# A change to a kernel

A Trainium2 kernel in raw Bass for eight cores. Each change is traced through the code before it is run; then its result is given, and at the end why.

## The inputs

From the reference program:

~~~python
D_MODEL = 1024
BATCH = 1
SEQ = 512
DEPTH = 2
DEC_BATCH = 8
DEC_SEQ = 4
PAST_LEN = 4096
PAGE_SIZE = 128
N_EVEN = (DEPTH + 1) // 2
N_ODD = DEPTH // 2
D_A = D_MODEL // 2
CONV_W = 31
D_B = D_MODEL // 2
POOL_WINDOWS = (2, 4, 8, 16)
N_POOL_GROUPS = len(POOL_WINDOWS)
POOL_G = D_B // N_POOL_GROUPS
MAX_WIN = max(POOL_WINDOWS)
D_C = D_MODEL
H_C = 8
DH_C = D_C // H_C
CHUNK = 128
D_FF = 4 * D_MODEL
N_MOD = 6
EPS = 1e-6
kernel_name = "hybrid_conv_pool_gmlp_decoder_step"
_drawn_inputs = setup_inputs
def setup_inputs(seed: int = 0) -> dict:
    key = jax.random.key(seed)
    ks = iter(jax.random.split(key, 40))
    f32 = jnp.float32
    nrm = lambda shape, s: jax.random.normal(next(ks), shape, f32) * s
    gain = lambda shape: 1.0 + nrm(shape, 0.1)
    return {
        "x_prompt": nrm((BATCH, SEQ, D_MODEL), 1.0),
        "x_sample": nrm((DEC_BATCH, DEC_SEQ, D_MODEL), 1.0),
        "c_prompt": nrm((BATCH, D_MODEL), 1.0),
        "c_sample": nrm((DEC_BATCH, D_MODEL), 1.0),
        "state_conv": nrm((N_EVEN, DEC_BATCH, CONV_W - 1, D_A), 0.5),
        "state_pool": nrm((N_EVEN, DEC_BATCH, MAX_WIN - 1, D_B), 1.0),
        "w_ada": nrm((DEPTH, D_MODEL, N_MOD * D_MODEL), 0.5 * D_MODEL ** -0.5),
        "b_ada": nrm((DEPTH, N_MOD * D_MODEL), 0.1),
        "g_mix": gain((DEPTH, D_MODEL)),
        "g_ffn": gain((DEPTH, D_MODEL)),
        "w_in_ab": nrm((N_EVEN, D_MODEL, 2 * D_A + D_B), D_MODEL ** -0.5),
        "w_dw": nrm((N_EVEN, CONV_W, D_A), CONV_W ** -0.5),
        "b_dw": nrm((N_EVEN, D_A), 0.02),
        "g_conv_ln": gain((N_EVEN, D_A)),
        "b_conv_ln": nrm((N_EVEN, D_A), 0.02),
        "w_pool": nrm((N_EVEN, N_POOL_GROUPS, POOL_G, POOL_G), POOL_G ** -0.5),
        "s_pool": gain((N_EVEN, D_B)),
        "w_out_ab": nrm((N_EVEN, D_A + D_B, D_MODEL), (D_A + D_B) ** -0.5),
        "w_in_c": nrm((N_ODD, D_MODEL, 2 * D_C), D_MODEL ** -0.5),
        "g_v_ln": gain((N_ODD, D_C)),
        "b_v_ln": nrm((N_ODD, D_C), 0.02),
        "w_spatial": nrm((N_ODD, H_C, CHUNK, CHUNK), CHUNK ** -0.5),
        "b_spatial": gain((N_ODD, H_C, CHUNK)),
        "w_out_c": nrm((N_ODD, D_C, D_MODEL), D_C ** -0.5),
        "w_ffn1": nrm((DEPTH, D_MODEL, D_FF), D_MODEL ** -0.5),
        "w_ffn2": nrm((DEPTH, D_FF, D_MODEL), D_FF ** -0.5),
        "g_final": gain((D_MODEL,)),
    }
def setup_inputs(seed=0):
    import zlib
    import numpy as np
    out = dict(_drawn_inputs(seed))
    spreads = {}
    factors = {'b_dw': 8.0, 'g_conv_ln': 3.177, 'b_conv_ln': 23.103, 'b_v_ln': 2.96, 's_pool': 2.822}
    for name, (base, spread) in spreads.items():
        noise = np.random.default_rng([zlib.crc32(name.encode()), seed]).standard_normal(out[name].shape)
        drawn = base * np.exp(spread * noise) if base else spread * noise
        out[name] = __import__('jax').numpy.asarray(drawn.astype(out[name].dtype))
    for name, factor in factors.items():
        out[name] = (out[name] * factor).astype(out[name].dtype)
    return out
~~~

## The kernel

This version passes the check below. Parts that the changes do not touch are left out, as marked.

~~~python
from contextlib import ExitStack
import numpy as np
import concourse.bass as bass
from concourse import mybir
ALU = mybir.AluOpType
ACT = mybir.ActivationFunctionType
F32 = mybir.dt.float32
F32R = mybir.dt.float32r
CORES = 8
P = 128
D = 1024
KT = D // P
# ... lines 13 to 17 left out
DA = D // 2
AT = DA // P
TAPS = 31
HIST = TAPS - 1
PHIST = 15
WINDOWS = (2, 4, 8, 16)
REACH = max(WINDOWS)
FF = 4 * D
QUARTERS = FF // D
HEADS = 8
EPS = 1e-6
NMOD = 6
SH1, SC1, GT1, SH2, SC2, GT2 = range(NMOD)
KINDS = {SH1: 0, SC1: 1, SH2: 2, SC2: 3}
HALO = 32
# ... lines 33 to 35 left out
USED = SECOND + SEQ_S
GROUPS = 4
GW = D // GROUPS
BANK = 512
# ... lines 40 to 44 left out
DVE_TILES = AT - 2
POOL_TILE, ACT_TILE = AT - 2, AT - 1
POOL_DIAGS, ACT_DIAGS = 2 * D // P, 8
CONV_STEPS = DVE_TILES * TAPS + 1
OUT_AB_ORDER = (2, 3, 0, 1)
# ... lines 50 to 52 left out
V_WDW = V_BDW + AT
V_GCLN = V_WDW + TAPS * AT
V_BCLN, V_SPOOL = V_GCLN + AT, V_GCLN + 2 * AT
V_ALL = V_SPOOL + AT
C_IDENT, C_SEL = 0, P
C_BAND = 2 * P
C_BAND_HALO = C_BAND + AT * P
C_MASK, C_MASK_HALO = C_BAND_HALO + AT * REACH, C_BAND_HALO + AT * REACH + 1
C_BS = C_MASK_HALO + 1
C_ALL = C_BS + HEADS
# ... lines 63 to 67 left out
        instruction.then_inc(self.sem, 1)
        self.n += 1
    def after(self):
        self.eng.wait_ge(self.sem, self.n)
def transposed_behind(order):
    return {order.index(("ffn2", layer, q, 0)) - 2: q for layer in (order[0][1],) for q in range(QUARTERS)}
def ffn_order(layer):
    steps = [("ffn1", 0), ("ffn1", 1), ("ffn2", 0), ("ffn1", 2), ("ffn2", 1), ("ffn1", 3), ("ffn2", 2), ("ffn2", 3)]
    return [(name, layer, q, c) for name, q in steps for c in range(4)]
def stream_order():
    def ada(layer, *kinds):
        return [("ada", layer, i, c) for i in kinds for c in range(4)]
    def four(name):
        return [(name, c) for c in range(4)]
    gate1, shift1, ffn0 = ada(1, GT1), ada(1, SH1), ffn_order(0)
    return [*ada(0, SH1, SC1), *four("in_ab"), ("in_pool", 0), ("in_pool", 1), *ada(0, SH2, SC2, GT1),
            *[("out_ab", c) for c in OUT_AB_ORDER], *ada(0, GT2), *shift1[:2], *ffn0[:2], *shift1[2:], *ffn0[2:],
            *ada(1, SC1), *gate1[:2], *four("in_v")[:2], *gate1[2:], *four("in_v")[2:], *four("in_u"), *ada(1, SH2),
            *four("out_c"), *ada(1, SC2), *ada(1, GT2), *ffn_order(1)]
ORDER = stream_order()
BLOCK_OF = {name: n for n, name in enumerate(ORDER)}
SPLITS = [n for n, name in enumerate(ORDER) if name[0] != "ada"]
SPLIT_OF = {ORDER[n]: s for s, n in enumerate(SPLITS)}
BY_BANK = (("out_ab", OUT_AB_ORDER[-1]), ("out_c", 3), *[("ffn2", layer, QUARTERS - 1, 3) for layer in range(2)])
def psum_uses():
# ... lines 93 to 102 stand in the diff
        return [f(0), f(1), *t(0), (("ffn", layer), "Y"), f(2), *t(1), f(3), *t(2), *t(3)]
    uses += ffn(0)
    uses += [("g_v", "F1"), (("ada", 1, SC1), "F0"), ("b_v", "F1"), (("xt", N_ODD, 0), "T0"), (("xt", N_ODD, 1), "T1"),
             ("g_final", "Y"), (("ada", 1, GT1), "F1"),
             ("in_v", "F0"), ("in_u", "F1"), ("spatial", "F0"), (("gate", 1, GT1), "Y"), (("ada", 1, SH2), "F1"),
             (("yt", 0), "T0"), (("yt", 1), "T1"), ("out_c", "Y"),
             (("ada", 1, SC2), "F0"), (("xt", N_FFN1, 0), "T0"), (("xt", N_FFN1, 1), "T1"),
             (("ada", 1, GT2), "F1"), (("gate", 1, GT2), "Y")]
    uses += ffn(1)
    count, of = {}, {}
    for name, region in uses:
        of[name] = (region, count.get(region, 0))
# ... lines 115 to 117 left out
def last_block(name):
    if name == "out_ab":
        return BLOCK_OF[(name, OUT_AB_ORDER[-1])]
    if name in ("in_ab", "in_v", "in_u", "out_c"):
        return BLOCK_OF[(name, 3)]
    if name == "in_ab_halo":
        return BLOCK_OF[("in_ab", 3)]
    if name == "in_pool":
        return BLOCK_OF[("in_pool", 1)]
# ... lines 127 to 133 left out
def full_counts():
    count, of = {}, {}
    for name, (region, _) in USE_OF.items():
# ... lines 137 to 141 left out
PIECES = [(N_X, 0), (N_X, 1), ("mix", "pooled"), ("mix", "convolved"), (N_FFN0, 0), (N_FFN0, 1),
# ... lines 143 to 153 left out
def decoder_step(nc, I, O):
    ctx = ExitStack()
    with ctx:
        def sb(name, shape, dt=F32, where=ctx):
            return where.enter_context(nc.sbuf_tensor(name, shape, dt))
        def sem(name):
            return ctx.enter_context(nc.semaphore(name))
        raw = sb("raw", [P, RING, BLOCK])
# ... lines 162 to 166 left out
        h_hi = sb("h_hi", [P, KT, P], F32R)
        h_lo = sb("h_lo", [P, KT, P], F32R)
# ... lines 169 to 174 left out
        slot = sb("slot", [P, C_ALL])
# ... lines 176 to 184 left out
        with ExitStack() as zone:
            x_halo = sb("x_halo", [HALO, D], where=zone)
            h_halo = sb("h_halo", [P, KT, HALO], where=zone)
            hist = sb("hist", [P, D], where=zone)
            hist_halo = sb("hist_halo", [P, 2, P], where=zone)
# ... lines 190 to 202 left out
        conv_n = acc.rearrange("p j c -> p (j c)")
# ... lines 204 to 228 left out
        sig_ready, tok_ready, a_ready, conv_step = sem("sig_ready"), sem("tok_ready"), sem("a_ready"), sem("conv_step")
# ... lines 230 to 236 left out
        def at(name):
            return region[USE_OF[name][0]]
        def full(eng, name):
            n = last_block(name)
            if n is None:
                eng.wait_ge(psum_full[USE_OF[name][0]], FULL_OF[name])
            else:
                eng.wait_ge(block_used, n + 1)
# ... lines 245 to 248 left out
        def freed(name):
            return psum_free[USE_OF[name][0]]
# ... lines 251 to 254 left out
        def _(sp):
# ... lines 256 to 271 left out
            sp.dma_start(slot[:, C_IDENT:C_IDENT + P], I["slot"][:, C_IDENT:C_IDENT + P]).then_inc(ident_loaded, 16)
# ... lines 273 to 275 left out
            sp.dma_start(slot[:, C_SEL:], I["slot"][:, C_SEL:]).then_inc(slot_loaded, 16)
            sp.wait_ge(zeroed, 2)
            sp.dma_start(hist[0:USED, :], I["hist"]).then_inc(hist_loaded, 16)
            sp.dma_start(hist_halo[:, :, :], I["hist_halo"]).then_inc(hist_loaded, 16)
# ... lines 280 to 286 left out
            for b in range(2):
                sp.wait_ge(out_ready[b], 1)
                cols = slice(b * BANK, (b + 1) * BANK)
                sp.dma_start(O["y"][:, cols], xn[:, cols]).then_inc(y_stored, 16)
# ... lines 291 to 294 left out
        def _(pool):
# ... lines 296 to 299 left out
            g.memset(hist[:, :], 0.0).then_inc(zeroed, 1)
# ... lines 301 to 312 left out
            pool.wait_ge(tok_ready, 4)
            g.dma_start(O["state"][0:USED, :], hist[0:USED, :]).then_inc(state_stored, 16)
            g.dma_start(O["state"][USED:USED + HIST, :], hist[P - HIST:P, :]).then_inc(state_stored, 16)
            g.dma_start(O["state_halo"], hist_halo[:, :, :]).then_inc(state_stored, 16)
# ... lines 317 to 319 left out
        def _(pe):
            def take(name):
                r_name, n = USE_OF[name]
                if n:
                    pe.wait_ge(psum_free[r_name], n)
                return region[r_name]
            def give(name, mm):
                mm.then_inc(psum_full[USE_OF[name][0]], 1)
            def piece_ready(name):
                pe.wait_ge(piece_lo, PIECE_OF[name] + 1)
            def transposes(name, src, rows_in):
                out = take(name)
                for i, ap in enumerate(src):
                    mm = nc.tensor.transpose(out[0:ap.shape[1], 0, i * rows_in:(i + 1) * rows_in], ap,
                                             ident[0:rows_in, 0:rows_in])
                give(name, mm)
# ... lines 336 to 339 left out
            def broadcast(name, i):
                out = take(name)
                for b in range(2):
                    mm = nc.tensor.matmul(out[:, b, :], ones[:, :], rows[:, i, b * BANK:(b + 1) * BANK], start=True, stop=True)
                give(name, mm)
            def ada(layer, i, lo=0, hi=4):
                out = take(("ada", layer, i)) if lo == 0 else at(("ada", layer, i))
                for c in range(lo, hi):
                    n = BLOCK_OF[("ada", layer, i, c)]
                    raw_landed(pe, n)
                    for kk in range(2):
                        k = 2 * c + kk
                        for grp in range(GROUPS):
                            src = kk * D + grp * GW
                            mm = nc.tensor.matmul(out[32 * grp:32 * grp + 32, 0, 0:GW], cT[:, k, :],
                                                  raw[:, n % RING, src:src + GW], start=(k == 0), stop=(k == KT - 1),
                                                  skip_group_check=True)
                    mm.then_inc(block_used, 1)
            def gate(layer, i, n):
                out = take(("gate", layer, i))
                pe.wait_ge(gate_rows_ready, n + 1)
                for grp in (0, 2, 1, 3):
# ... lines 362 to 364 left out
                    mm = nc.tensor.matmul(out[:, grp // 2, grp % 2 * GW:(grp % 2 + 1) * GW], slot[part, C_SEL:C_SEL + P],
                                          gate_rows[part, n % 2, :], start=True, stop=True, skip_group_check=True)
                    if grp == 2:
                        mm.then_inc(gate_half, 1)
                give(("gate", layer, i), mm)
            def product(name, out, k0, act, first, last, signal=True):
                s, by_bank = SPLIT_OF[name], name in BY_BANK
                banks = out.shape[1]
                for half in range(2):
                    parts_ready(pe, s, half)
                    n = (2 * s + half) % HALVES
                    w = (w_hi[:, n, :], w_lo[:, n, :])
                    for piece in range(2):
                        b, kk = (half, piece) if by_bank else (piece, half) if banks == 2 else (0, 2 * half + piece)
                        for i, (a, c) in enumerate(((0, 0), (0, 1), (1, 0))):
                            mm = nc.tensor.matmul(out[:, b, :], act[a][:, k0 + kk, :], w[c][:, piece * BANK:(piece + 1) * BANK],
                                                  start=(first and kk == 0 and i == 0),
                                                  stop=(last and kk == 4 // banks - 1 and i == 2), skip_group_check=True)
                    if half == 0:
                        mm.then_inc(half_used, 1)
                    elif signal:
                        mm.then_inc(block_used, 1)
            def halo_product(name, out, k0, parts, first, last):
                n = BLOCK_OF[name]
                w = raw[:, n % RING, :].rearrange("p (k v g n) -> p k g v n", v=parts, g=GROUPS, n=P)
                kts = w.shape[1]
                for kk in range(kts):
                    for grp in range(GROUPS):
                        mm = nc.tensor.matmul(out[32 * grp:32 * grp + 32, 0:parts * P], h_halo[:, k0 + kk, :], w[:, kk, grp],
                                              start=(first and kk == 0), stop=(last and kk == kts - 1), skip_group_check=True)
                mm.then_inc(block_used, 1)
# ... lines 396 to 401 left out
            def ffn(layer, norm):
                order = ffn_order(layer)
                behind = transposed_behind(order)
                outs = {}
                for n, (name, _, q, c) in enumerate(order):
                    if name == "ffn1":
                        if c == 0:
                            outs[q] = take(("f", layer, q))
                        if q == 0 and c in (0, 2):
                            piece_ready((norm, c // 2))
                        product(order[n], outs[q], 2 * c, (h_hi, h_lo), c == 0, c == 3)
                    else:
                        if q == 0 and c == 0:
                            outs["sum"] = take(("ffn", layer))
                        if c in (0, 2):
                            piece_ready(("ft", layer, q, c // 2))
                        parts = (h_hi, h_lo) if q == QUARTERS - 1 else (ft_hi, ft_lo)
                        product(order[n], outs["sum"], 2 * c, parts, q == 0 and c == 0, q == QUARTERS - 1 and c == 3)
                    if layer == 0 and n == 1:
                        ada(1, SH1, 2, 4)
                    if n in behind:
                        q = behind[n]
                        pe.wait_ge(square_ready, layer * QUARTERS + q + 1)
                        for b in range(2):
                            parts = [r[:, q % 2, k * P:(k + 1) * P] for k in range(4 * b, 4 * b + 4)]
                            transposes(("ft", layer, q, b), parts, P)
            pe.wait_ge(c_silu, 1)
            ada(0, SH1)
            pe.wait_ge(ident_loaded, 16)
            norm_transposes(N_X, xn)
            ada(0, SC1, 0, 2)
            pe.wait_ge(xn_ready, XN_OF[N_HALO] + 1)
            transposes("halo_t", [x_halo[:, k * P:(k + 1) * P] for k in range(KT)], HALO)
            ada(0, SC1, 2, 4)
            out, out_halo = take("in_ab"), take("in_ab_halo")
            for c in range(4):
                if c in (0, 2):
                    piece_ready((N_X, c // 2))
                product(("in_ab", c), out, 2 * c, (h_hi, h_lo), c == 0, c == 3, signal=False)
                if c == 0:
# ... lines 442 to 464 stand in the diff
                    first = HALO - HIST + tap
                    for bank, tile, matrix, n, ready, used in (
                            (0, POOL_TILE, pool_diag, POOL_DIAGS, pool_diag_ready, pool_diag_used),
                            (1, ACT_TILE, diag, ACT_DIAGS, diag_ready, diag_used)):
                        pe.wait_ge(ready, tap + 1)
                        mm = nc.tensor.matmul(conv[:, bank, 0:P], matrix[:, tap % n, :], a_ext[:, tile, first:first + P],
                                              start=(tap == 0), stop=(tap == TAPS - 1), skip_group_check=True)
                        if tap < TAPS - 1:
                            mm.then_inc(used, 1)
# ... lines 474 to 480 stand in the diff
            for i in range(AT):
# ... lines 482 to 507 stand in the diff
            mixer_product(3)
            ada(0, GT2)
            ada(1, SH1, 0, 2)
            norm_transposes(N_FFN0, xn)
            gate(0, GT2, 1)
            ffn(0, N_FFN0)
            pe.wait_ge(const_ready, 3)
            pe.wait_ge(rows_loaded, 16)
            broadcast("g_v", 0)
            ada(1, SC1, 0, 3)
            broadcast("b_v", 1)
            ada(1, SC1, 3, 4)
            norm_transposes(N_ODD, xn)
            broadcast("g_final", 2)
            ada(1, GT1, 0, 2)
            piece_ready((N_ODD, 1))
            projection("in_v", (h_hi, h_lo), lambda: ada(1, GT1, 2, 4))
            projection("in_u", (h_hi, h_lo))
            out = take("spatial")
            pe.wait_ge(ws_masked, 1)
            pe.wait_ge(v_ready, 1)
            for i in range(HEADS):
                mm = nc.tensor.matmul(out[:, i // 4, i % 4 * P:(i % 4 + 1) * P], ws_t[:, i, :], v[:, i * P:(i + 1) * P],
                                      start=True, stop=True, skip_group_check=True)
            give("spatial", mm)
            gate(1, GT1, 2)
            ada(1, SH2, 0, 3)
# ... lines 535 to 537 left out
            ada(1, SH2, 3, 4)
            piece_ready(("yt", 1))
            projection("out_c", (h_hi, h_lo))
            ada(1, SC2)
            ada(1, GT2, 0, 1)
            norm_transposes(N_FFN1, xn)
            ada(1, GT2, 1, 4)
            gate(1, GT2, 3)
            ffn(1, N_FFN1)
        @block.scalar
        def _(act):
            own = Own(act, act_step)
            sc = nc.scalar
            def half_hi(name, half):
                n, s = BLOCK_OF[name], SPLIT_OF[name]
                if s >= 2 and half == 0:
                    act.wait_ge(half_used, s - 1)
                elif s >= 2:
                    act.wait_ge(block_used, SPLITS[s - 2] + 1)
                raw_landed(act, n)
                sc.activation(w_hi[:, (2 * s + half) % HALVES, :], raw[:, n % RING, half * D:(half + 1) * D], ACT.Copy)\
                  .then_inc(hi_ready, 1)
            def weights_hi(name):
                for half in range(2):
                    half_hi(name, half)
            def four_hi(name, lo=0, hi=4):
                for c in range(lo, hi):
                    weights_hi((name, c))
# ... lines 566 to 579 left out
            def made_hi(dst, src, name):
                if name in MADE_OF:
                    act.wait_ge(piece_made, MADE_OF[name] + 1)
                sc.activation(dst, src, ACT.Copy).then_inc(piece_hi, 1)
            def norm_pieces_hi(layer, norm, sh, sc_):
# ... lines 585 to 593 left out
                act.sem_inc(freed(name), 1)
# ... lines 595 to 601 left out
            def copy_out(dst, name, signal=None):
                full(act, name)
                sc.activation(dst, wide(at(name)), ACT.Copy).then_inc(freed(name), 1)
            def ffn_hi(layer, lo, hi):
                for name in ffn_order(layer)[lo:hi]:
                    weights_hi(name)
            def diagonals(lo, hi):
                for tap in range(lo, hi):
                    if tap >= ACT_DIAGS:
                        act.wait_ge(diag_used, tap - ACT_DIAGS + 1)
                    w = V_WDW + tap * AT + ACT_TILE
                    sc.activation(diag[:, tap % ACT_DIAGS, :], ident, ACT.Copy, scale=vec[:, w:w + 1]).then_inc(diag_ready, 1)
            def ffn(layer):
                order = ffn_order(layer)
                behind = transposed_behind(order)
                for n in range(len(order)):
                    if n in behind:
                        q = behind[n]
                        psum_pieces_hi(h_hi if q == QUARTERS - 1 else ft_hi, [("ft", layer, q, b) for b in range(2)])
                    name, _, q, c = order[n]
                    if name == "ffn1" and c == 3:
                        f = ("f", layer, q)
                        full(act, f)
                        if layer or q >= 2:
                            before = (layer, q - 2) if q >= 2 else (layer - 1, q + 2)
                            act.wait_ge(psum_full["T1"], FULL_OF[("ft", *before, 1)])
                        elif q == 0:
                            act.wait_ge(state_stored, 16 * 3)
                        sc.activation(r[:, q % 2, :], wide(at(f)), ACT.Relu).then_inc(relu_ready, 1)
                        act.wait_ge(relu_ready, layer * QUARTERS + q + 1)
                        act.sem_inc(freed(f), 1)
                        sc.activation(r[:, q % 2, :], r[:, q % 2, :], ACT.Square).then_inc(square_ready, 1)
                    if n + AHEAD < len(order):
                        weights_hi(order[n + AHEAD])
            act.wait_ge(c_loaded, 16)
            sc.activation(c_sig[:, :, :], c_rows[:, :, :], ACT.Sigmoid).then_inc(c_sigmoid, 1)
            act.wait_ge(const_ready, 3)
            std(N_X)
            std(N_HALO)
            weights_hi(("in_ab", 0))
# ... lines 642 to 653 stand in the diff
            full(act, "a_halo_t")
            sc.activation(a_ext[:, :, 0:HALO], at("a_halo_t")[:, 0, 0:AT * HALO].rearrange("p (j t) -> p j t", j=AT),
                          ACT.Copy).then_inc(a_ready, 1)
# ... lines 657 to 662 stand in the diff
            act.sem_inc(freed("pool_d"), 1)
            diagonals(ACT_DIAGS, TAPS // 2)
            full(act, "pool_mix")
            for i in range(AT):
                own.step(sc.activation(h[:, AT + i, :], at("pool_mix")[:, 0, i * P:(i + 1) * P], ACT.Copy,
                                       scale=vec[:, V_SPOOL + i:V_SPOOL + i + 1]))
            own.after()
            act.sem_inc(freed("pool_mix"), 1)
# ... lines 671 to 688 stand in the diff
            added_std(0, N_FFN0)
            norm_pieces_hi(0, N_FFN0, SH2, SC2)
            ffn_hi(0, 0, 2)
            copy_out(gates[:, 1, :], ("gate", 0, GT2))
            ffn_hi(0, 2, AHEAD)
            ffn(0)
            copy_out(g_v, "g_v")
            added_std(1, N_ODD)
            copy_out(b_v, "b_v")
            norm_pieces_hi(1, N_ODD, SH1, SC1)
            copy_out(g_final, "g_final")
            four_hi("in_v")
            four_hi("in_u")
            std(N_V)
            full(act, "in_u")
            sc.activation(u[:, :], wide(at("in_u")), ACT.Copy).then_inc(u_ready, 1)
            act.wait_ge(u_ready, 1)
            act.sem_inc(freed("in_u"), 1)
            copy_out(gates[:, 0, :], ("gate", 1, GT1))
            psum_pieces_hi(h_hi, [("yt", 0), ("yt", 1)])
            four_hi("out_c")
            added_std(2, N_FFN1)
            norm_pieces_hi(1, N_FFN1, SH2, SC2)
            ffn_hi(1, 0, 1)
            copy_out(gates[:, 1, :], ("gate", 1, GT2))
# ... lines 714 to 716 left out
            for b in range(2):
                act.wait_ge(x_added, 2 * len(GATED) - 1 + b)
                cols = slice(b * BANK, (b + 1) * BANK)
                own.step(sc.activation(xn[:, cols], x[:, cols], ACT.Square, scale=D ** -0.5, accum_out=squares[b]))
# ... lines 721 to 729 left out
        def _(dve):
            own = Own(dve, dve_step)
            dv = nc.vector
            def half_lo(name, half):
                n, s = BLOCK_OF[name], SPLIT_OF[name]
                dve.wait_ge(hi_ready, 2 * s + half + 1)
                buf = (2 * s + half) % HALVES
                dv.tensor_tensor(w_lo[:, buf, :], raw[:, n % RING, half * D:(half + 1) * D],
                                 w_hi[:, buf, :].bitcast(F32), ALU.subtract).then_inc(lo_ready, 1)
            def weights_lo(name):
                for half in range(2):
                    half_lo(name, half)
            def four_lo(name, lo=0, hi=4):
                for c in range(lo, hi):
                    weights_lo((name, c))
# ... lines 745 to 752 left out
            def mean_square(norm, rows_in=P):
                joined(norm, 2, rows_in)
                mean, var, out = [stat[0:rows_in, norm, i:i + 1] for i in (12, 13, 14)]
                dv.scalar_tensor_tensor(out, mean, mean, var, ALU.mult, ALU.add).then_inc(var_ready, 1)
            def variance(norm, halves):
                moments(norm, halves)
                joined(norm, len(halves))
                dv.tensor_copy(stat[:, norm, 14:15], stat[:, norm, 13:14]).then_inc(var_ready, 1)
# ... lines 761 to 768 left out
            def normalise(norm, dst, src, rows_in=P):
                dv.tensor_scalar(dst, src, inverse_root(norm, rows_in), None, ALU.mult).then_inc(xn_ready, 1)
            def modulation(layer, i):
                name, kind = ("ada", layer, i), KINDS[i]
                full(dve, name)
                own.after()
                dv.transpose(mod_t.rearrange("p k c -> p (k c)"), at(name)[:, 0, 0:GW]).then_inc(freed(name), 1)
                dve.wait_ge(freed(name), USE_OF[name][1] + 1)
                dst = mod[:, layer, kind]
                bias = vec[:, V_BADA + (layer * len(KINDS) + kind) * KT:][:, 0:KT].unsqueeze(2).broadcast_to([P, KT, 2])
                own.step(dv.tensor_tensor(dst, mod_t[:, :, 0:2], bias, ALU.add))
                if i in (SC1, SC2):
                    gain = vec[:, (V_GMIX if i == SC1 else V_GFFN) + layer * KT:][:, 0:KT]
                    own.after()
                    own.step(dv.scalar_tensor_tensor(dst, dst, 1.0, gain.unsqueeze(2).broadcast_to([P, KT, 2]),
                                                     ALU.add, ALU.mult))
            def gate(layer, i, n):
# ... lines 786 to 790 left out
                dve.sem_inc(freed(name), 1)
            def modulated(layer, norm, sh, sc):
                own.after()
                dve.sem_inc(mod_ready, 1)
                shift, scale = mod[:, layer, KINDS[sh]], mod[:, layer, KINDS[sc]]
                for b in range(2 if norm == N_X else 1):
                    ks, name = slice(4 * b, 4 * b + 4), ("xt", norm, b)
                    full(dve, name)
                    parts = [(h[:, ks, lo:hi], at(name)[:, 0, :].rearrange("p (k t) -> p k t", t=P)[:, :, lo:hi],
# ... lines 800 to 804 left out
                    dve.sem_inc(freed(name), 1)
# ... lines 806 to 808 left out
                    dve.sem_inc(piece_made, 1)
            def piece(dst_lo, src, dst_hi, name):
                dve.wait_ge(piece_hi, PIECE_OF[name] + 1)
                return dv.tensor_tensor(dst_lo, src, dst_hi.bitcast(F32), ALU.subtract).then_inc(piece_lo, 1)
# ... lines 813 to 816 left out
            def psum_pieces_lo(lo, hi, names):
                for b, name in enumerate(names):
# ... lines 819 to 822 left out
                    dve.sem_inc(freed(name), 1)
            def add(cols):
                dv.tensor_tensor(x[:, cols], x[:, cols], xn[:, cols], ALU.add).then_inc(x_added, 1)
            def gated_add(name, n):
                gate_name = (("gate", 0, GT1), ("gate", 0, GT2), ("gate", 1, GT1), ("gate", 1, GT2))[n]
                dve.wait_ge(freed(gate_name), USE_OF[gate_name][1] + 1)
                dve.wait_ge(half_used, SPLIT_OF[ORDER[last_block(name)]] + 1)
                def product(cols):
                    out = wide(at(name))
                    own.step(dv.tensor_tensor(xn[:, cols], out[:, cols], gates[:, n % 2, cols], ALU.mult))
# ... lines 833 to 838 left out
                add(SECOND_BANK)
                dve.sem_inc(freed(name), 1)
            def ffn_lo(layer, lo, hi):
                for name in ffn_order(layer)[lo:hi]:
                    weights_lo(name)
            def ffn(layer):
                order = ffn_order(layer)
                behind = transposed_behind(order)
                for n in range(len(order)):
                    if n in behind:
                        q = behind[n]
                        lo, hi = (h_lo, h_hi) if q == QUARTERS - 1 else (ft_lo, ft_hi)
                        psum_pieces_lo(lo, hi, [("ft", layer, q, b) for b in range(2)])
                    if n + AHEAD < len(order):
                        weights_lo(order[n + AHEAD])
                    if layer == 0 and n == 0:
                        modulation(1, SH1)
            dve.wait_ge(c_sigmoid, 1)
            dve.wait_ge(const_ready, 1)
            dv.tensor_tensor(cT[:, :, 0:2], c_rows[:, :, :], c_sig[:, :, :], ALU.mult).then_inc(c_silu, 1)
# ... lines 859 to 867 left out
            modulation(0, SH1)
            modulation(0, SC1)
            modulated(0, N_X, SH1, SC1)
            piece(h_lo[:, 0:4, :], h[:, 0:4, :], h_hi[:, 0:4, :], (N_X, 0))
            weights_lo(("in_ab", 0))
            piece(h_lo[:, 4:, :], h[:, 4:, :], h_hi[:, 4:, :], (N_X, 1))
            shift, scale = [mod[:, 0, KINDS[i], :, 0:1].broadcast_to([P, KT, HALO]) for i in (SH1, SC1)]
            full(dve, "halo_t")
            dv.tensor_tensor(h_halo[:, :, :], at("halo_t")[:, 0, 0:KT * HALO].rearrange("p (k t) -> p k t", k=KT), scale,
                             ALU.mult).then_inc(freed("halo_t"), 1)
# ... lines 878 to 884 stand in the diff
                     (hist_halo[:, 0, :], hist_halo[:, 1, :], slot[:, C_MASK_HALO:C_MASK_HALO + 1], sig_halo, "in_ab_halo", P))
            for i, (past, _, mask, sigmoid, name, cols) in enumerate(parts):
                dve.wait_ge(sig_ready, i + 1)
# ... lines 888 to 898 stand in the diff
                        n = tap * DVE_TILES + j
                        src = a_ext[:, j, HALO - HIST + tap:HALO - HIST + tap + P]
                        w = vec[:, V_WDW + tap * AT + j:V_WDW + tap * AT + j + 1]
                        if tap == 0:
                            dv.tensor_scalar(acc[:, j, :], src, w, vec[:, V_BDW + j:V_BDW + j + 1], ALU.mult, ALU.add)\
                              .then_inc(conv_step, 1)
                        else:
                            dve.wait_ge(conv_step, n - DVE_TILES + 1)
# ... lines 907 to 915 stand in the diff
            bias = vec[:, V_BDW + DVE_TILES:V_BDW + AT].unsqueeze(2).broadcast_to([P, AT - DVE_TILES, P])
# ... lines 917 to 931 stand in the diff
                own.step(dv.tensor_scalar(affine[:, j, :], at("conv_n")[:, 1, j * P:(j + 1) * P], gain, bias, ALU.mult, ALU.add))
            own.after()
# ... lines 934 to 941 stand in the diff
            gated_add("out_ab", 0)
            normalise(N_FFN0, xn[:, :], x[:, :])
            gate(0, GT2, 1)
            modulated(0, N_FFN0, SH2, SC2)
            norm_pieces_lo(N_FFN0)
            ffn_lo(0, 0, AHEAD)
            ffn(0)
            gated_add(("ffn", 0), 1)
            normalise(N_ODD, xn[:, :], x[:, :])
            modulation(1, SC1)
            modulated(1, N_ODD, SH1, SC1)
            norm_pieces_lo(N_ODD)
            four_lo("in_v")
            gate(1, GT1, 2)
            four_lo("in_u")
            full(dve, "in_v")
            variance(N_V, [at("in_v")[:, b, :] for b in range(2)])
            own.step(dv.tensor_scalar(v[:, :], wide(at("in_v")), stat[:, N_V, 12:13], inverse_root(N_V),
                                      ALU.subtract, ALU.mult))
            own.after()
            dve.sem_inc(freed("in_v"), 1)
            own.step(dv.tensor_tensor(v[:, :], v[:, :], g_v, ALU.mult))
            own.after()
            dv.tensor_tensor(v[:, :], v[:, :], b_v, ALU.add).then_inc(v_ready, 1)
            full(dve, "spatial")
            dve.wait_ge(u_ready, 1)
            for i in range(HEADS):
                cols = slice(i * P, (i + 1) * P)
                own.step(dv.scalar_tensor_tensor(u[:, cols], at("spatial")[:, i // 4, i % 4 * P:(i % 4 + 1) * P],
                                                 slot[:, C_BS + i:C_BS + i + 1], u[:, cols], ALU.add, ALU.mult))
            own.after()
            dve.sem_inc(freed("spatial"), 1)
            dve.sem_inc(y_ready, 1)
            psum_pieces_lo(h_lo, h_hi, [("yt", 0), ("yt", 1)])
            four_lo("out_c")
            modulation(1, SH2)
            gated_add("out_c", 2)
            normalise(N_FFN1, xn[:, :], x[:, :])
            modulation(1, SC2)
# ... lines 981 to 988 left out
            dv.tensor_tensor(u[:, SECOND_BANK], x[:, SECOND_BANK], g_final[:, SECOND_BANK], ALU.mult).then_inc(scaled, 1)
            rstd = inverse_root(N_FINAL)
            dve.sem_inc(rstd_ready, 1)
# ... lines 992 to 999 left out
    I = {n: nc.dram_tensor(f"in_{n}", s, F32, kind="ExternalInput").ap() for n, s in ins.items()}
# ... lines 1001 to 1003 left out
def weight_block(w, name):
    kind, c = name[0], name[-1]
    if kind == "ada":
        _, layer, i, _ = name
# ... lines 1008 to 1018 left out
    elif kind == "ffn1":
        _, layer, q, _ = name
        b = w["w_ffn1"][layer][ROWS * c:ROWS * (c + 1), q * D:(q + 1) * D]
    elif kind == "ffn2":
        _, layer, q, _ = name
# ... lines 1024 to 1054 left out
def kernel(**inputs):
# ... lines 1056 to 1073 left out
    for core in ROLES:
        x, x_halo = np.zeros((P, D), f32), np.zeros((HALO, D), f32)
        hist, hist_halo = np.zeros((USED, D), f32), np.zeros((HALO, D), f32)
        slot = slot_constants(core)
# ... lines 1078 to 1097 left out
        hist_halo = np.ascontiguousarray(hist_halo.reshape(HALO, 2, GROUPS, P).transpose(2, 0, 1, 3).reshape(P, 2, P))
# ... lines 1099 to 1112 left out
        for at in (0, SECOND):
# ... lines 1114 to 1120 left out
~~~

## The check

Each version is built for the chip and then run in the instruction-level simulator with its race detector on. The run must end, and the outputs must be finite and agree with the reference within bounds. A version can fail by a data race, a semaphore race, a deadlock, NaN or inf, wrong values, a read of memory that it has not written, or a refusal by the build. The simulator fills memory that was never written with NaN and refuses most reads of bytes that still belong to an earlier tile.

## Change 1, to the kernel above

~~~diff
--- before.py
+++ after.py
@@ -93,10 +93,10 @@
     uses = [(("ada", 0, SH1), "F1"), (("xt", N_X, 0), "T0"), (("xt", N_X, 1), "T1"), (("ada", 0, SC1), "Y"),
             ("halo_t", "F0"),
             ("in_ab", "F0"), ("in_ab_halo", "Y"), ("in_pool", "F1"),
-            ("a_t", "T1"), ("a_halo_t", "F0"), (("ada", 0, SH2), "T0"), ("pool_d", "F1"), ("conv_pe", "F0"),
-            ("pool_mix", "Y"), (("ada", 0, SC2), "T1"), (("ada", 0, GT1), "F1"), (("gate", 0, GT1), "F1"),
-            ("conv_t", "T0"), ("out_ab", "Y"),
-            ("conv_n", "F0"), (("ada", 0, GT2), "F0"), (("ada", 1, SH1), "F1"),
+            ("a_t", "T1"), ("a_halo_t", "F0"), ("conv_pe", "F0"), ("pool_d", "F1"),
+            ("pool_mix", "Y"), (("ada", 0, SH2), "T1"), ("conv_t", "T0"), (("ada", 0, SC2), "F1"),
+            ("conv_n", "F0"), (("ada", 0, GT1), "T1"), ("out_ab", "Y"), (("gate", 0, GT1), "F1"),
+            (("ada", 0, GT2), "F0"), (("ada", 1, SH1), "F1"),
             (("xt", N_FFN0, 0), "T0"), (("xt", N_FFN0, 1), "T1"), (("gate", 0, GT2), "Y")]
     def ffn(layer):
         f, t = (lambda q: (("f", layer, q), f"F{q % 2}")), (lambda q: [(("ft", layer, q, b), f"T{b}") for b in range(2)])
@@ -442,23 +442,14 @@
                     pe.wait_ge(halo_made, 1)
                 halo_product(("in_ab", c), out_halo[:, 0, :], 2 * c, 2, c == 0, c == 3)
             out = take("in_pool")
-            for c in range(2):
-                product(("in_pool", c), out[:, 0:1, :], 4 * c, (h_hi, h_lo), c == 0, c == 1, signal=False)
-                halo_product(("in_pool", c), out[:, 1, :], 4 * c, 1, c == 0, c == 1)
+            product(("in_pool", 0), out[:, 0:1, :], 0, (h_hi, h_lo), True, False, signal=False)
+            pe.wait_ge(tok_ready, 1)
+            transposes("a_t", [hist[:, j * P:(j + 1) * P] for j in range(AT)], P)
+            halo_product(("in_pool", 0), out[:, 1, :], 0, 1, True, False)
             pe.wait_ge(tok_ready, 2)
-            transposes("a_t", [hist[:, j * P:(j + 1) * P] for j in range(AT)], P)
             transposes("a_halo_t", [hist_halo[:, 0, :]], P)
-            ada(0, SH2)
-            out = take("pool_d")
-            pe.wait_ge(tok_ready, 4)
-            for i in range(AT):
-                cols = slice(DA + i * P, DA + (i + 1) * P)
-                nc.tensor.matmul(out[:, 0, i * P:(i + 1) * P], hist[:, cols], slot[:, C_BAND + i * P:C_BAND + (i + 1) * P],
-                                 start=True, stop=False, skip_group_check=True)
-                mm = nc.tensor.matmul(out[:, 0, i * P:i * P + REACH], hist_halo[:, 1, :],
-                                      slot[:, C_BAND_HALO + i * REACH:C_BAND_HALO + (i + 1) * REACH], start=False, stop=True,
-                                      skip_group_check=True)
-            give("pool_d", mm)
+            product(("in_pool", 1), out[:, 0:1, :], 4, (h_hi, h_lo), False, True, signal=False)
+            halo_product(("in_pool", 1), out[:, 1, :], 4, 1, False, True)
             conv = take("conv_pe")
             def convolve(lo, hi):
                 for tap in range(lo, hi):
@@ -474,7 +465,18 @@
                         elif bank:
                             give("conv_pe", mm)
             pe.wait_ge(a_ready, 2)
-            convolve(0, TAPS // 2)
+            convolve(0, 4)
+            out = take("pool_d")
+            pe.wait_ge(tok_ready, 4)
+            for i in range(AT):
+                cols = slice(DA + i * P, DA + (i + 1) * P)
+                nc.tensor.matmul(out[:, 0, i * P:(i + 1) * P], hist[:, cols], slot[:, C_BAND + i * P:C_BAND + (i + 1) * P],
+                                 start=True, stop=False, skip_group_check=True)
+                mm = nc.tensor.matmul(out[:, 0, i * P:i * P + REACH], hist_halo[:, 1, :],
+                                      slot[:, C_BAND_HALO + i * REACH:C_BAND_HALO + (i + 1) * REACH], start=False, stop=True,
+                                      skip_group_check=True)
+            give("pool_d", mm)
+            convolve(4, TAPS // 2)
             out = take("pool_mix")
             pe.wait_ge(pool_w_loaded, 16)
             pe.wait_ge(d_ready, 1)
@@ -482,26 +484,27 @@
                 mm = nc.tensor.matmul(out[:, 0, i * P:(i + 1) * P], w_pool[:, i, :], d[:, i, :], start=True, stop=True,
                                       skip_group_check=True)
             give("pool_mix", mm)
-            ada(0, SC2, 0, 2)
+            ada(0, SH2, 0, 2)
             convolve(TAPS // 2, TAPS)
-            ada(0, SC2, 2, 4)
+            ada(0, SH2, 2, 4)
             pe.wait_ge(conv_step, CONV_STEPS)
             transposes("conv_t", [acc[:, j, :] for j in range(AT)], P)
-            ada(0, GT1, 0, 3)
-            piece_ready(("mix", "pooled"))
-            out = take("out_ab")
-            def mixer_product(i):
-                c = OUT_AB_ORDER[i]
-                product(("out_ab", c), out, 2 * c, (h_hi, h_lo), i == 0, i == 3)
+            ada(0, SC2)
             pe.wait_ge(xn_ready, XN_OF[N_CONV] + 1)
             out_n = take("conv_n")
             for bank in range(2):
                 for j in range(AT):
                     mm = nc.tensor.transpose(out_n[:, bank, j * P:(j + 1) * P], conv_n[:, j * P:(j + 1) * P], ident)
             give("conv_n", mm)
-            ada(0, GT1, 3, 4)
+            ada(0, GT1, 0, 1)
+            piece_ready(("mix", "pooled"))
+            out = take("out_ab")
+            def mixer_product(i):
+                c = OUT_AB_ORDER[i]
+                product(("out_ab", c), out, 2 * c, (h_hi, h_lo), i == 0, i == 3)
             mixer_product(0)
             mixer_product(1)
+            ada(0, GT1, 1, 4)
             piece_ready(("mix", "convolved"))
             mixer_product(2)
             gate(0, GT1, 0)
@@ -642,12 +645,14 @@
             for b in range(2):
                 made_hi(h_hi[:, 4 * b:4 * b + 4, :], h[:, 4 * b:4 * b + 4, :], (N_X, b))
             four_hi("in_ab", 1, 4)
-            four_hi("in_pool", 0, 2)
+            weights_hi(("in_pool", 0))
+            half_hi(("in_pool", 1), 0)
             table_of(ACT.Sigmoid)
-            diagonals(0, ACT_DIAGS)
             full(act, "in_ab")
             sc.activation(sig[:, :], at("in_ab")[:, 1, :], ACT.Sigmoid).then_inc(sig_ready, 1)
             sc.activation(sig_halo[:, :], at("in_ab_halo")[:, 0, P:2 * P], ACT.Sigmoid).then_inc(sig_ready, 1)
+            half_hi(("in_pool", 1), 1)
+            diagonals(0, 4)
             full(act, "a_t")
             sc.activation(a_ext[:, :, HALO:HALO + P], at("a_t")[:, 0, :].rearrange("p (j t) -> p j t", j=AT), ACT.Copy)\
               .then_inc(a_ready, 1)
@@ -657,6 +662,7 @@
             act.wait_ge(a_ready, 2)
             act.sem_inc(freed("a_t"), 1)
             act.sem_inc(freed("a_halo_t"), 1)
+            diagonals(4, ACT_DIAGS)
             full(act, "pool_d")
             sc.activation(d[:, :, :], at("pool_d")[:, 0, :].rearrange("p (j t) -> p j t", j=AT), ACT.Copy).then_inc(d_ready, 1)
             act.wait_ge(d_ready, 1)
@@ -671,18 +677,18 @@
             act.sem_inc(piece_made, 1)
             made_hi(h_hi[:, AT:, :], h[:, AT:, :], ("mix", "pooled"))
             diagonals(TAPS // 2, TAPS)
-            for c in (2, 3):
-                weights_hi(("out_ab", c))
             table_of(ACT.Sqrt)
             std(N_CONV)
             table_of(ACT.Sigmoid)
+            weights_hi(("out_ab", 2))
             full(act, "conv_n")
             for j in range(AT):
                 sc.activation(affine_sig[:, j, :], at("conv_n")[:, 0, j * P:(j + 1) * P], ACT.Sigmoid,
                               bias=vec[:, V_BCLN + j:V_BCLN + j + 1], scale=vec[:, V_GCLN + j:V_GCLN + j + 1])\
                     .then_inc(affine_ready, 1)
+            weights_hi(("out_ab", 3))
+            made_hi(h_hi[:, 0:AT, :], h[:, 0:AT, :], ("mix", "convolved"))
             weights_hi(("out_ab", 0))
-            made_hi(h_hi[:, 0:AT, :], h[:, 0:AT, :], ("mix", "convolved"))
             weights_hi(("out_ab", 1))
             table_of(ACT.Sqrt)
             copy_out(gates[:, 0, :], ("gate", 0, GT1))
@@ -878,7 +884,8 @@
             dve.wait_ge(freed("halo_t"), USE_OF["halo_t"][1] + 1)
             dv.tensor_tensor(h_halo[:, :, :], h_halo[:, :, :], shift, ALU.add).then_inc(halo_made, 1)
             four_lo("in_ab", 1, 4)
-            four_lo("in_pool", 0, 2)
+            weights_lo(("in_pool", 0))
+            half_lo(("in_pool", 1), 0)
             dve.wait_ge(slot_loaded, 16)
             dve.wait_ge(hist_loaded, 32)
             parts = ((hist[:, 0:DA], hist[:, DA:D], slot[:, C_MASK:C_MASK + 1], sig, "in_ab", DA),
@@ -888,11 +895,7 @@
                 dv.tensor_tensor(sigmoid[:, :], at(name)[:, 0, 0:cols], sigmoid[:, :], ALU.mult).then_inc(freed(name), 1)
                 dve.wait_ge(freed(name), USE_OF[name][1] + 1)
                 dv.scalar_tensor_tensor(past, sigmoid[:, :], mask, past, ALU.mult, ALU.add).then_inc(tok_ready, 1)
-            full(dve, "in_pool")
-            for i, (_, past, mask, _, _, cols) in enumerate(parts):
-                dv.scalar_tensor_tensor(past, at("in_pool")[:, i, 0:cols], mask, past, ALU.mult, ALU.add).then_inc(tok_ready, 1)
-            dve.wait_ge(tok_ready, 4)
-            dve.sem_inc(freed("in_pool"), 1)
+            half_lo(("in_pool", 1), 1)
             def convolve(lo, hi):
                 for tap in range(lo, hi):
                     for j in range(DVE_TILES):
@@ -907,9 +910,14 @@
                             dv.scalar_tensor_tensor(acc[:, j, :], src, w, acc[:, j, :], ALU.mult, ALU.add)\
                               .then_inc(conv_step, 1)
             dve.wait_ge(a_ready, 2)
-            split = TAPS * 3 // 4
-            convolve(0, split)
-            modulation(0, SH2)
+            early, split = 5, TAPS * 3 // 4
+            convolve(0, early)
+            full(dve, "in_pool")
+            for i, (_, past, mask, _, _, cols) in enumerate(parts):
+                dv.scalar_tensor_tensor(past, at("in_pool")[:, i, 0:cols], mask, past, ALU.mult, ALU.add).then_inc(tok_ready, 1)
+            dve.wait_ge(tok_ready, 4)
+            dve.sem_inc(freed("in_pool"), 1)
+            convolve(early, split)
             piece(h_lo[:, AT:, :], h[:, AT:, :], h_hi[:, AT:, :], ("mix", "pooled"))
             convolve(split, TAPS)
             full(dve, "conv_pe")
@@ -917,15 +925,14 @@
             dv.tensor_tensor(acc[:, DVE_TILES:, :], at("conv_pe")[:, :, 0:P], bias, ALU.add).then_inc(conv_step, 1)
             dve.wait_ge(conv_step, CONV_STEPS)
             dve.sem_inc(freed("conv_pe"), 1)
-            weights_lo(("out_ab", 2))
             full(dve, "conv_t")
             variance(N_CONV, [at("conv_t")[:, 0, :]])
-            weights_lo(("out_ab", 3))
+            modulation(0, SH2)
             dv.tensor_scalar(conv_n[:, :], at("conv_t")[:, 0, :], stat[:, N_CONV, 12:13], inverse_root(N_CONV),
                              ALU.subtract, ALU.mult).then_inc(xn_ready, 1)
             dve.wait_ge(xn_ready, XN_OF[N_CONV] + 1)
             dve.sem_inc(freed("conv_t"), 1)
-            modulation(0, SC2)
+            weights_lo(("out_ab", 2))
             full(dve, "conv_n")
             for j in range(AT):
                 gain, bias = vec[:, V_GCLN + j:V_GCLN + j + 1], vec[:, V_BCLN + j:V_BCLN + j + 1]
@@ -934,8 +941,10 @@
             dve.wait_ge(affine_ready, AT)
             dve.sem_inc(freed("conv_n"), 1)
             dv.tensor_tensor(h[:, 0:AT, :], affine[:, :, :], affine_sig[:, :, :], ALU.mult).then_inc(piece_made, 1)
+            weights_lo(("out_ab", 3))
+            piece(h_lo[:, 0:AT, :], h[:, 0:AT, :], h_hi[:, 0:AT, :], ("mix", "convolved"))
             weights_lo(("out_ab", 0))
-            piece(h_lo[:, 0:AT, :], h[:, 0:AT, :], h_hi[:, 0:AT, :], ("mix", "convolved"))
+            modulation(0, SC2)
             dve.wait_ge(bias_loaded, 16 * GROUPS)
             gate(0, GT1, 0)
             weights_lo(("out_ab", 1))
~~~

### Trace

1. Hunks in order.
- `psum_uses`: SH2 moves T0→T1, SC2 T1→F1, GT1 F1→T1; conv_pe comes before pool_d and conv_n before out_ab.
- PE, in_pool: split into two blocks with `a_t` and `a_halo_t` between them; `ada(0, SH2)` and pool_d leave.
- PE, convolve: taps 0–3, pool_d, then taps 4–14.
- PE, tail: SH2 replaces SC2 around the second convolve; SC2 follows conv_t; conv_n follows; then GT1 chunk 0, mixer 0 and 1, and GT1 chunks 1–3.
- ACT: in_pool halves and diagonals are reordered; out_ab 2 and 3 move around conv_n.
- DVE: in_pool halves are reordered; the in_pool add goes inside convolve; the modulations and out_ab pieces are reordered.

2. PSUM region chains. T1 runs xt1, a_t, SH2, GT1, xt(N_FFN0,1). PE takes a_t, then SH2, then GT1, in that order. F1 runs SH1, in_pool, pool_d, SC2, gate GT1, ada(1,SH1), and PE takes them in that order. F0 runs halo_t, in_ab, a_halo_t, conv_pe, conv_n, GT2, also in PE order. T0 runs xt0, conv_t, xt. Y runs SC1, in_ab_halo, pool_mix, out_ab, gate GT2. The frees must keep the same order. For F1, in_pool is freed by DVE, pool_d by ACT after `pool_d` is full, and SC2 by the DVE modulation. Each take waits for the preceding free, so the chains hold.

3. in_pool split. `product(("in_pool", 0), ...)` writes bank 0 of F1 and `halo_product` writes bank 1, and each bank has its own first matmul. The a_t transposes between them go to T1, so their clearing of bits stays in another bank. Block 0 signals through its halo product, after its main product in PE order. MATMULs complete in program order, so block_used still counts in_pool 0 and then in_pool 1.

4. Is hist read too early? `pe.wait_ge(tok_ready, 1)` precedes the transposes of `hist[:, j*P...]` for j 0–3, which are columns 0–511. DVE's first increment follows the write of `hist[:, 0:DA]`. The second covers hist_halo plane 0, and PE waits for 2 before reading it. The later in_pool adds write columns 512–1023 and plane 1, which are disjoint. PE waits for tok_ready 4 before pool_d, so both later adds are covered.

5. Can the convolve stage deadlock? PE waits a_ready 2. ACT supplies it after diagonals 0–3 and the full a_t and a_halo_t. PE taps 0–3 need ACT diagonals 0–3, which are issued. pool_d needs DVE's in_pool free. DVE reaches it after taps 0–4, which depend on a_ready and conv_step alone. ACT then makes diagonals 4–7 and waits for pool_d. PE's tap 4 lies behind pool_d, so there is no cycle. ACT's second in_pool half comes before a_t is needed. `halo_product(("in_pool", 0))` needs only raw and `h_halo`, for which PE has already waited through `halo_made`. in_pool 1 needs `half_lo(("in_pool", 1), 1)`, which DVE issues before its a_ready wait.

6. LayerNorm part. DVE waits for conv_t, which PE issues after SH2 chunks 2–3. `modulation(0, SH2)` waits for SH2's blocks, already used by then. PE issues SC2, then waits xn_ready. DVE supplies it with ACT's `std(N_CONV)`. PE's out_ab 2 needs w_hi from ACT and w_lo from DVE, both issued without any wait on later PE work. Nothing is stuck here.

7. Does the PE still consume raw blocks in stream order? `stream_order` is untouched: `*ada(0, SH2, SC2, GT1), *[("out_ab", c) for c in OUT_AB_ORDER]`. Let n0 = BLOCK_OF[("ada",0,GT1,0)]. Then GT1 chunks 1, 2, 3 are n0+1, n0+2, n0+3. out_ab 2, 3, 0, 1 are n0+4 to n0+7. By count, 8+4+2 = 14 blocks precede SH2, so SH2 is 14–17, SC2 18–21, GT1 22–25, and out_ab 26–29.

The old PE text used 22, 23, 24, then 25, then 26 and 27. The new text uses 22, then `mixer_product(0)` = 26, `mixer_product(1)` = 27, and only then `ada(0, GT1, 1, 4)` = 23, 24, 25. Each adds 1 to block_used:
- after block 22, value 23;
- after 26, value 24;
- after 27, value 25;
- after 23, value 26;
- after 24, value 27;
- after 25, value 28.

8. What do the values mean to readers? `full` waits `block_used, n + 1` with n the last block, and `half_hi` waits `SPLITS[s - 2] + 1`. Both treat the value n+1 as "all blocks through n are used". Value 24 now arrives when block 23 (GT1 chunk 1) has not been read, and value 25 when 24 has not been read either.

9. Consequence in the ring. `raw[:, n % RING, ...]` is reused by block n+RING. The SP loader lines and RING are left out. The counter available to say that an ada block has been read is block_used, since `ada` signals nothing else. A refill of slot 23 % RING gated on value 24 may start once mixer 0 finishes. PE then still has all of mixer 1 to run before its matmuls read `raw[:, 23 % RING, ...]`. The DMA write and this PE read have no order. Landing of block 23 was already satisfied, so the landing wait does not protect it.

10. Consequence in PSUM, independent of the loader. The ada branch of `last_block` is left out, but GT1 has no `give`, so its readers can only use its last block, 25: value 26. DVE's `gate(0, GT1, 0)` waits for that. It is met after chunk 1 (block 23), while chunks 2 and 3 are still accumulating into T1. DVE then reads a bank that PE is writing, and the sum lacks K tiles. DVE's `weights_lo(("out_ab", 0))` before the gate does not order it behind chunk 3: out_ab 0 is split s, and its second-half wait in ACT is `SPLITS[s-2]+1` = 27, met after chunk 2 (block 24). At that point PE is starting or running chunk 3. Hence even the latest path leaves chunk 3 unordered with DVE's read.

11. Might it hang first? Before mixer 1 block_used is 24, and block 27 must have landed. That holds if RING is at least 4. RING is unseen; the deep weight lookahead makes a smaller ring unlikely. out_ab 0 needs value 27, which PE reaches without further help from ACT. No hang is shown.

12. Weighing. The counter out of step with ORDER gives two unordered pairs. One is the DMA refill against the PE read of GT1 chunks 1–3; the other is the DVE gate read against PE matmuls in T1. The refill would be met first and the second follows closely. Wrong gate values would come too, but a detector should stop earlier. A semaphore complaint on the slot's landing count is a lesser possibility. The forecast is a data race.

Verdict before the run: it fails with a data race (chance of passing: 5 in 100).

### Result

The version failed with a data race.

~~~text
RaceCondition: Single-core race (core 0)
READ(raw) without proper synchronization with prior op WRITE(raw) that updates raw_full1 to 64, but this READ only waited on raw_full1 >= 48. The prior op is SDMA packets on HWDGE queue of SP (qSPDynamicHW) engines 0,1,2,3,4,5,6,7,8,9,10,11,12,13,14,15 (#49 on engine 0).
Prior Instruction I-120 :  SP DMACopy out=[dt.float32@raw_set+2048:[[22528, 128], [1, 2048]]] in=[dt.float32@in_stream_set+8912896:[[2048, 128], [1, 2048]]] queue=qSPDynamicHW mode=Copy oob_is_err=True cce_op=AluOpType.bypass single_packet=False ant_dge_precooked=True  update:S[raw_full1]+=16
Current Instruction I-920 :  PE Matmult out=[dt.float32@psum_set+2560:[[4096, 32], [1, 256]]] in=[dt.float32@raw_set+2048:[[22528, 128], [1, 256]], dt.float32@cT_set+64:[[256, 128], [1, 32]]] start_tensor_calc=False stop_tensor_calc=False tile_size=(128, 32) tile_position=(0, 0) 
~~~

## Trying a fix

Step 9 found this: the write that brings `raw_full1` to 64 refills slot 1 before I-920, a GT1 chunk 1 matmul waiting only for 48, has read it. Step 7's count must match the stream, so `stream_order` has to adopt PE's new sequence, keeping the change.

~~~diff
--- before.py
+++ after.py
@@ -81,6 +81,7 @@
         return [(name, c) for c in range(4)]
     gate1, shift1, ffn0 = ada(1, GT1), ada(1, SH1), ffn_order(0)
-    return [*ada(0, SH1, SC1), *four("in_ab"), ("in_pool", 0), ("in_pool", 1), *ada(0, SH2, SC2, GT1),
-            *[("out_ab", c) for c in OUT_AB_ORDER], *ada(0, GT2), *shift1[:2], *ffn0[:2], *shift1[2:], *ffn0[2:],
+    gate0, mixer = ada(0, GT1), [("out_ab", c) for c in OUT_AB_ORDER]
+    return [*ada(0, SH1, SC1), *four("in_ab"), ("in_pool", 0), ("in_pool", 1), *ada(0, SH2, SC2),
+            *gate0[:1], *mixer[:2], *gate0[1:], *mixer[2:], *ada(0, GT2), *shift1[:2], *ffn0[:2], *shift1[2:], *ffn0[2:],
             *ada(1, SC1), *gate1[:2], *four("in_v")[:2], *gate1[2:], *four("in_v")[2:], *four("in_u"), *ada(1, SH2),
             *four("out_c"), *ada(1, SC2), *ada(1, GT2), *ffn_order(1)]
~~~

PE now uses GT1 chunk 0 as block 22, out_ab 2 and 3 as 23 and 24, GT1 chunks 1 to 3 as 25 to 27, and out_ab 0 and 1 as 28 and 29, so `block_used` again counts in stream order for refills and for DVE's gate read. The order of the splits stays. The host packing and loader lines are left out; they likely follow `ORDER`, as the interleaved in_v and gate1 suggest. A hidden second fault in the moved parts is the main risk. Chance of passing: 87 in 100.

The patched version passed the check.

The pass confirms that listing the blocks in PE's new order cures the fault; the patched version was not run on a chip. It gives up no part of the change and adds no wait. "`stream_order` has to adopt" is too strong: PE's `ada(0, GT1, 1, 4)` before `mixer_product(0)` would also match, at the cost of the move. "refills slot 1 before I-920" should read: nothing orders the two. The host packing and the loader were guessed.

## Why change 1 failed

The rule comes from the code: `block_used` is one running count, and a value of n + 1 is taken to mean that every block up to n in `ORDER` has been read. Before the change PE's reads followed `ORDER`, so each value named the blocks really read; no other printed count tells the loader that an ada block is free. The change read blocks 26 and 27 before 23 to 25, so value 24 came while block 23 was unread. The write in the message starts at 8912896 = 34 × 262144 elements of the stream, which is block 34 if the stream is packed in `ORDER`; that block reuses the slot of block 23.

A chip could be harmed: DMA and PE are independent, and while mixer 1 runs the refill may overwrite block 23 before PE reads it (not run).

The trace in hindsight. The forecast was right, and by the real cause. Steps 7 to 9 decided it, and they hold; the count of 14 blocks before SH2 is right when recounted.

Step 9 left the loader and RING open. The message's partition step of 22528 is 11 × 2048, so the ring has 11 slots, which also settles step 11's doubt about a small ring. The loader's wait stays unprinted.

Step 10 relied on the unprinted ada branch of `last_block` and the unprinted wait in DVE's `gate`. Its second fault, value 26 met before chunks 2 and 3, was not reported. DVE's `weights_lo(("out_ab", 0))` stands before the gate and depends on ACT's wait for 27, which comes after chunk 2, so only chunk 3 is unordered with the gate read. Step 10's "the sum lacks K tiles" and step 12's "Wrong gate values would come too" therefore state as certain what is only possible. In the patched version GT1 chunk 3 is block 27, read last of its group, so value 28 is sound if that branch names the group's last block, as is likely.

To carry over. When a change moves PE's reads of streamed blocks, renumber them against `ORDER` and compare each `block_used` value with the blocks really read by then, since both the ring refill and the PSUM readers depend on it.
